# A change to a kernel

A Trainium2 kernel in raw Bass. Each change is traced through the code before it is run; then its result is given, and at the end why.

## The inputs

From the reference program:

~~~python
D_MODEL = 1024
BATCH = 1
SEQ = 2048
DEPTH = 1
DEC_BATCH = 1
DEC_SEQ = 32
PAST_LEN = 2048
CHUNK = 64
POOL_WINDOWS = (2, 4, 8, 16)
N_POOL_GROUPS = 4
POOL_GROUP_DIM = 128
POOL_WIDTH = N_POOL_GROUPS * POOL_GROUP_DIM
POOL_OUT_GROUP = D_MODEL // N_POOL_GROUPS
POOL_BUF = max(POOL_WINDOWS) - 1
N_HEADS = 8
N_KV_HEADS = 2
HEAD_DIM = 64
Q_GROUP = N_HEADS // N_KV_HEADS
ATTN_WIDTH = N_HEADS * HEAD_DIM
KV_WIDTH = N_KV_HEADS * HEAD_DIM
WINDOW = 128
WINDOW_CHUNKS = WINDOW // CHUNK
ROPE_DIM = HEAD_DIM // 4
ROPE_THETA = 500000.0
D_FF = 4 * D_MODEL
RMS_EPS = 1e-6
IN_WIDTH = POOL_WIDTH + ATTN_WIDTH + 2 * KV_WIDTH + 2 * D_MODEL
kernel_name = "hybrid_pool_swa_sink_streaming_step"
_drawn_inputs = setup_inputs
def setup_inputs(seed: int = 0) -> dict:
    key = jax.random.key(seed)
    ks = jax.random.split(key, 20)
    f32 = jnp.float32
    kv_buf = min(WINDOW, PAST_LEN)
    n = lambda k, s, sc: jax.random.normal(k, s, f32) * sc
    return {
        "x_prompt": n(ks[0], (BATCH, SEQ, D_MODEL), 1.0),
        "x_sample": n(ks[1], (DEC_BATCH, DEC_SEQ, D_MODEL), 1.0),
        "cache_k": n(ks[2], (DEPTH, DEC_BATCH, kv_buf, N_KV_HEADS, HEAD_DIM), 1.0),
        "cache_v": n(ks[3], (DEPTH, DEC_BATCH, kv_buf, N_KV_HEADS, HEAD_DIM), 1.0),
        "state_pool": n(ks[4], (DEPTH, DEC_BATCH, POOL_BUF, POOL_WIDTH), 1.0),
        "norm_mix": 1.0 + n(ks[5], (DEPTH, D_MODEL), 0.02),
        "w_in": n(ks[6], (DEPTH, D_MODEL, IN_WIDTH), D_MODEL ** -0.5),
        "sinks": n(ks[7], (DEPTH, N_HEADS), 0.5),
        "w_pool": n(ks[8], (DEPTH, N_POOL_GROUPS, POOL_GROUP_DIM, POOL_OUT_GROUP), POOL_GROUP_DIM ** -0.5),
        "pool_scale": 1.0 + n(ks[9], (DEPTH, D_MODEL), 0.02),
        "w_attn_up": n(ks[10], (DEPTH, ATTN_WIDTH, D_MODEL), ATTN_WIDTH ** -0.5),
        "w_out": n(ks[11], (DEPTH, D_MODEL, D_MODEL), D_MODEL ** -0.5),
        "norm_mlp": 1.0 + n(ks[12], (DEPTH, D_MODEL), 0.02),
        "w_up": n(ks[13], (DEPTH, D_MODEL, D_FF), D_MODEL ** -0.5),
        "w_down": n(ks[14], (DEPTH, D_FF, D_MODEL), D_FF ** -0.5),
        "norm_final": 1.0 + n(ks[15], (D_MODEL,), 0.02),
    }
def setup_inputs(seed=0):
    import zlib
    import numpy as np
    out = dict(_drawn_inputs(seed))
    spreads = {}
    factors = {'sinks': 8.0, 'pool_scale': 6.159, 'norm_mlp': 3.367, 'norm_final': 2.844}
    for name, (base, spread) in spreads.items():
        noise = np.random.default_rng([zlib.crc32(name.encode()), seed]).standard_normal(out[name].shape)
        drawn = base * np.exp(spread * noise) if base else spread * noise
        out[name] = __import__('jax').numpy.asarray(drawn.astype(out[name].dtype))
    for name, factor in factors.items():
        out[name] = (out[name] * factor).astype(out[name].dtype)
    return out
~~~

## The kernel

This version passes the check below. Parts that the changes do not touch are left out, as marked.

~~~python
from contextlib import ExitStack
import numpy as np
import concourse.bass as bass
from concourse import mybir
F32 = mybir.dt.float32
F32R = mybir.dt.float32r
ALU = mybir.AluOpType
ACT = mybir.ActivationFunctionType
AX = mybir.AxisListType.X
P = 128
D = 1024
KD = D // P
SEQ, DEC = 2048, 32
TB = 512
NB = SEQ // TB
# ... lines 16 to 19 left out
NJ = 4
# ... lines 21 to 28 left out
CMAX = TB + DEC
# ... lines 30 to 56 left out
WS = CMAX // 2
SB = NB - 1
QW = 4 * P
PAIRS = 4
# ... lines 61 to 86 left out
def build(nc, x_blocks, x_last, weights, consts, vectors, tables, state_s, kcache_t, vcache, kold, vold,
          y_blocks, y_last, k_new, v_new, p_new, k_old_out, v_old_out, ks_new, vs_new, ps_new):
    with ExitStack() as ctx:
        def sem(name):
            return ctx.enter_context(nc.semaphore(name))
        class Signal:
            def __init__(self, name, items):
                self.sem = sem(name)
                self.count = {item: n + 1 for n, item in enumerate(items)}
        def cols(b):
            return CMAX if b == SB else TB
# ... lines 98 to 100 left out
        def region(size):
            at = top[0]
            top[0] = at + (size + 31) // 32 * 32
            return at
        def place(name, shape, at, dt=F32):
            return nc.alloc_sbuf_tensor_at(name, shape, dt, offset=at)
        def own(name, shape, dt=F32):
            return place(name, shape, region(4 * int(np.prod(shape[1:]))), dt)
        n7_bytes = 7 * PAIRS * HT * 4
        n_bytes = KD * CMAX * 4
        hT = own("hT", [P, KD, CMAX])
        at_x = region(KD * CMAX * 4)
# ... lines 113 to 123 stand in the diff
        columns = own("columns", [P, 7, 4])
        carry, carry_s, state = (own(n, [P, G, 16]) for n in ("carry", "carry_s", "state"))
        assert top[0] <= 229344
        nH, nL = place("nH", [P, KD, CMAX], at_n, F32R), place("nL", [P, KD, CMAX], at_n + n_bytes, F32R)
        n_tail = at_n + 2 * n_bytes
        rope = place("rope", [P, 2, CMAX], n_tail)
        qbuf = place("qbuf", [P, NJ * CMAX], n_tail + 8 * CMAX)
        pr = place("pr", [P, 2, 4 * P], n_tail + 24 * CMAX)
        prT = place("prT", [P, 2, 4 * P], n_tail + 24 * CMAX + 4096)
        n7H, n7L = (place(f"n7{x}", [P, 7, PAIRS, HT], at_n + i * n7_bytes, F32R) for i, x in enumerate("HL"))
        midH, midL = place("midH", [P, KD, CMAX], at_m, F32R), place("midL", [P, KD, CMAX], at_m + n_bytes, F32R)
        m_tail = at_m + 2 * n_bytes
        attH, attL = (place(f"att{x}", [P, NJ, CMAX], m_tail + i * 16 * CMAX, F32R) for i, x in enumerate("HL"))
        vA = place("vA", [P, NT, P], m_tail + 32 * CMAX)
        vS = place("vS", [KEYS_S, P], m_tail + 32 * CMAX + 2048)
        kcT = place("kcT", [P, CH], m_tail + 32 * CMAX + 2560)
        m7H, m7L = (place(f"m7{x}", [P, 7, PAIRS, HT], at_m + i * n7_bytes, F32R) for i, x in enumerate("HL"))
        last_bytes = 7 * PAIRS * WS * 4
# ... lines 142 to 144 left out
        nlH, nlL = (place(f"nl{x}", [P, 7, PAIRS, WS], at_n_last + i * last_bytes, F32R) for i, x in enumerate("HL"))
        mlH, mlL = (place(f"ml{x}", [P, 7, PAIRS, WS], at_m_last + i * last_bytes, F32R) for i, x in enumerate("HL"))
        half_bytes = RING * QW * 4
        wring = place("wring", [P, RING, 2, QW], at_w, F32R)
        wm = [place(f"wm{h}", [P, 2, 2, WIDTH], at_w + h * half_bytes, F32R) for h in range(2)]
        xbs = [place(f"xb{h}", [P, 3, XWMAX], at_w + h * half_bytes) for h in range(2)]
        diffs = [place(f"diff{h}", [P, XWMAX], at_w + h * half_bytes + 12 * XWMAX) for h in range(2)]
# ... lines 152 to 157 stand in the diff
        fsq = place("fsq", [P, 4, WS], at_z)
        wsum = [place("wsum0", [P, 4, QW], m_tail), place("wsum1", [P, 4, QW], n_tail + 8 * CMAX)]
        wsplit = [place("wsplit0", [P, 3, 2, QW], m_tail + 4 * QW * 4, F32R),
                  place("wsplit1", [P, 3, 2, QW], at_w + half_bytes, F32R)]
# ... lines 162 to 175 left out
        auxA = ctx.enter_context(nc.psum_tensor("auxA", [P, 2, 512], F32))
        auxB = ctx.enter_context(nc.psum_tensor("auxB", [P, 2, 512], F32))
        def pview(t, b):
            return t[:, 0:2, 0:WS] if b == SB else t[:, 0:1, 0:TB]
        def sview(ap, b):
            return ap[:, 0:cols(b)].rearrange("p (s n) -> p s n", s=2 if b == SB else 1)
        def f(ap):
            return ap.bitcast(F32)
        def wide(b):
            return WS if b == SB else HT
# ... lines 186 to 193 left out
        def z(b, j, lo, hi, step=1):
# ... lines 195 to 204 left out
        y_out = [sem(f"y_out{i}") for i in range(KD // 2)]
# ... lines 206 to 216 left out
        blocks = range(NB)
        later = range(1, NB)
        norms = [("x", 0)]
        for b in blocks:
            norms += [("h", b)] + ([("x", b + 1)] if b + 1 < NB else []) + [("f", b)]
        def tile_at(kind, b, k):
            if kind == "x" or (kind, b) == ("h", 0):
                return k
            return ORD[k] if kind == "h" or b == 0 else FK[k]
# ... lines 226 to 231 stand in the diff
        s_nH = Signal("gained_high", [(*n, k) for n in plain for k in range(KD)])
        s_nL = Signal("gained_low", [(*n, k) for n in plain for k in range(KD)])
        s_rc, s_fc = sem("inverse_copied"), sem("half_inverse_copied")
        s_fl, s_fly = sem("last_tiles_gained"), sem("last_tiles_normed")
        s_tab = Signal("angles_scaled", [(b,) for b in blocks])
        s_y = Signal("y_normed", [(b, k) for b in blocks for k in range(KD)])
# ... lines 238 to 292 left out
        s_fsum, s_froot, s_fr = (Signal(f"half_{n}", [(0,), (1,)]) for n in ("squares_summed", "root_taken", "root_inverted"))
        s_fg = Signal("half_gained", [(GAINED_AT[k],) for k in sorted(GAINED_AT)])
        s_fy = Signal("first_half_normed", [(GAINED_AT[k],) for k in sorted(GAINED_AT)])
        def wait(eng, signal, *item):
            eng.wait_ge(signal.sem, signal.count[item])
# ... lines 298 to 354 left out
        def inverse(kind):
            return acc if kind == "f" else rms
        def squares_bank(kind, b):
            return (kind, b) not in (("x", 0), ("h", 0))
        def squares(kind, b, k):
            if (kind, b) == ("x", 0):
                return sview(hT[:, k, :], b)
            if (kind, b) == ("f", 0) and k > 0:
                return prod[k % 2][:, 1:2, :]
            if squares_bank(kind, b):
                return sview(acc, b) if k == 0 else pview(auxA, b) if b == SB else auxA[:, 1:2, :]
            return sview(sq[:, k % 2, :], b)
        def half(ap, side):
# ... lines 368 to 373 stand in the diff
            return half(acc, side) if m == 0 else fsq[:, square_place(side, m), :]
        block = ctx.enter_context(nc.Block())
        @block.sync
        def _(sp):
            def raw_place_free(*item):
                for before in raw_free[item]:
                    wait_split_low(sp, *before)
                    if before[0] == "plain":
                        wait(sp, s_S, before[2] // 2)
            def load_mixer_unit(b, i):
                raw_place_free("mix", b, i)
                w, slot = unit_width(i), raw_at["mix", b, i]
                sp.dma_start(raw[:, slot // 2, 0:w], weights[unit_row(b, i), :, 0:w]).then_inc(raw_in[slot], 16)
            def load_plain_unit(n):
                raw_place_free("plain", 0, n)
                slot = raw_at["plain", 0, n]
                sp.dma_start(raw[:, slot // 2, :], weights[plain_row(n), :, :]).then_inc(raw_in[slot], 16)
            def load_raw_token(b, t):
# ... lines 392 to 394 left out
                if r in (1, 2, 4):
                    tile, lo = (j + PAIRS, QW) if r == 4 else (j, (r - 1) * QW)
                    src = weights[mlp_row(ph // 2, ph % 2, tile), :, lo:lo + QW]
                else:
                    src = sums_d[ph * PAIRS + j, :, SUM[r], :]
                sp.dma_start(rawq[:, slot, :], src).then_inc(raw_in[slot], 16)
            def load_split_token(b, t):
                ph, (j, r) = t // NT7, pair_product(b, t)
                if t < 4:
                    wait(sp, s_pL, b, G - 1)
                else:
                    wait_product(sp, b, M_MLP - 2 + (t - 4) // 2)
                at = SPLIT_PHASES.index(ph) * PAIRS + j
                slot = ring_slot(b, t)
                sp.dma_start(f(wring[:, slot, :, :]), split_d[at, :, SUM[r], :, :]).then_inc(ring_in[slot], 16)
            def load_rope(b):
                if b > 0:
                    wait(sp, s_q, b - 1, NJ)
                sp.dma_start(rope[:, :, 0:cols(b)], tables[:, :, b * TB:b * TB + cols(b)]).then_inc(rope_in, 16)
            sp.dma_start(vec[:, :], vectors).then_inc(vec_in, 16)
            load_mixer_unit(0, 0)
            for k in range(KD):
                sp.dma_start(xT[:, k, 0:TB], x_blocks[0, :, k, :]).then_inc(x_first[k], 16)
            load_mixer_unit(0, 1)
            sp.dma_start(cst[:, :], consts).then_inc(const_in, 16)
# ... lines 420 to 422 left out
            sp.dma_start(state[:, :, :], state_s).then_inc(sample_in, 16)
            sp.dma_start(k_old_out, kold).then_inc(copy_out, 16)
            sp.dma_start(v_old_out, vold).then_inc(copy_out, 16)
# ... lines 426 to 429 left out
            for n in range(2 * KD * NQ):
                load_plain_unit(n)
                if n == 3:
                    wait(sp, s_h, 0, KD - 1)
                    sp.dma_start(xT[:, :, 0:TB], x_blocks[1, :, :, :]).then_inc(x_in, 16)
            for b in later:
                for i in range(RAW if b > 1 else 0, M_MLP):
                    load_mixer_unit(b, i)
                    if (b, i) == (SB, RAW):
                        wait_token(sp, b - 1, TOKENS - 1)
                        sp.dma_start(kcT[:, :], kcache_t).then_inc(sample_in, 16)
                        sp.dma_start(vS[DEC:KEYS_S, :], vcache).then_inc(sample_in, 16)
                if b == 1:
                    for s in range(2):
                        sp.wait_ge(set_out[s], set_count[PHASES * PAIRS - 2 + s])
                ahead = 0
                for t in range(-RING, TOKENS):
                    for r in raw_tokens(b, ahead, t + 14):
                        if b < SB and r >= TOKENS - NT7 + 21:
                            wait_token(sp, b, TOKENS - NT7 + 8)
# ... lines 450 to 453 left out
                    if b + 1 < NB and 0 <= t < NT7 and t % 3 == 2 and t // 3 < KD:
                        k = t // 3
                        if k == 0:
                            wait(sp, s_h, b, KD - 1)
                        src = x_last[:, k, :] if b + 1 == SB else x_blocks[b + 1, :, k, :]
                        sp.dma_start(xT[:, k, 0:cols(b + 1)], src).then_inc(x_in, 16)
                    if b + 1 < NB and t == TOKENS - NT7 + 13:
                        wait_token(sp, b, TOKENS - NT7 - 1)
                        load_rope(b + 1)
                    if b + 1 < NB and t in (TOKENS - 16, TOKENS - 12, TOKENS - 8, TOKENS - 4):
                        load_mixer_unit(b + 1, (t - TOKENS + 16) // 4)
            sp.wait_ge(copy_out, 32)
            for part in (0, 2, 1, 3):
# ... lines 467 to 472 stand in the diff
        def _(pe):
            def stream(out, b, lhs, rhs, first, last):
                for s, lo, hi in ((0, 0, WS), (1, WS, CMAX)) if b == SB else ((0, 0, TB),):
                    ins = nc.tensor.matmul(out[:, s, 0:hi - lo], lhs, rhs[:, lo:hi], start=first, stop=last)
                return ins
            def three(out, b, wslot, off, high, low, k, first, last):
                wh, wl = wslot[:, 0, off:off + P], wslot[:, 1, off:off + P]
                stream(out, b, wh, high[:, k, :], first, False)
                stream(out, b, wh, low[:, k, :], False, False)
                return stream(out, b, wl, high[:, k, :], False, last)
            def product(b, i, high, low, nk, before_k=None):
                wslot = wm[HALF[b]][:, i % 2]
                for k in range(nk):
                    if before_k:
                        before_k(k)
                    ins = three(prod[i % 2], b, wslot, k * P, high, low, k, k == 0, k == nk - 1)
# ... lines 489 to 502 left out
            def mixer_product(b, i):
                kind, m = PLAN[b][i]
                wait_split_low(pe, "mix", b, i)
                high, low, nk = {"ao": (attH, attL, NJ), "out": (midH, midL, KD)}.get(kind, (nH, nL, KD))
# ... lines 507 to 515 left out
                def before(k):
                    if i == 0:
                        wait(pe, s_nL, "x", b, k)
                    if i == M_OUT:
                        wait(pe, s_mL, b, k)
# ... lines 521 to 534 stand in the diff
            def sum_first_half():
                wait(pe, s_root, "h", SB)
                pe.wait_ge(s_fa.sem, s_fa.count[0, 7])
                nc.tensor.matmul(auxA[:, 0, 0:WS], ones[:, :], acc[:, 0:WS], start=True, stop=True).then_inc(s_fsum.sem, 1)
            def sum_second_half():
                wait(pe, s_fa, 1, 6)
                nc.tensor.matmul(auxA[:, 1, 0:WS], ones[:, :], acc[:, WS:CMAX], start=True, stop=False)
                wait(pe, s_fs, 1, 7)
                nc.tensor.matmul(auxA[:, 1, 0:WS], ones[:, :], half_square(1, 7), start=False, stop=True).then_inc(s_fsum.sem, 1)
            def transpose_v(b):
                wait(pe, s_vn, b)
                if b > 0:
                    wait(pe, s_root, "f", b - 1)
                else:
                    wait(pe, s_root, "x", b)
                    pe.wait_ge(const_in, 16)
                for t in range(NT):
                    ins = nc.tensor.transpose(auxA[:, 1, t * P:(t + 1) * P], work[:, 1, t * P:(t + 1) * P], ident)
                if b == SB:
                    ins = nc.tensor.transpose(auxA[0:DEC, 0, 0:P], work[:, 1, TB:CMAX], ident)
                ins.then_inc(s_vt.sem, 1)
            def scores(b, c):
# ... lines 557 to 563 left out
                for g in range(KV):
                    rows, bank = slice(g * HD, (g + 1) * HD), auxA[:, g, :]
# ... lines 566 to 647 left out
            def token(b, ph, k, kps):
# ... lines 649 to 682 left out
                high, low = m7(b) if down else n7(b)
                for kp in kps:
# ... lines 685 to 689 left out
                    xh, xl = high[:, QUAD[r], kp, :], low[:, QUAD[r], kp, :]
# ... lines 691 to 695 left out
            def phase(b, ph):
                every = (0, 1, 2, 3)
                if ph % 2:
                    for kps in ((0, 1), (2,), (3,)):
                        for k in range(6):
                            token(b, ph, k, kps)
# ... lines 702 to 708 stand in the diff
                        token(b, ph, k, (3,))
                else:
                    for k in range(6):
                        token(b, ph, k, every)
                    if ph == 2 and b + 1 < NB:
                        sum_squares("x", b + 1)
# ... lines 715 to 731 left out
        def _(act):
            def copy(out, in_, scale=1.0):
                return nc.scalar.activation(out, in_, ACT.Copy, scale=scale)
            def split_high(b, i):
                wait_raw(act, "mix", b, i)
                w = unit_width(i)
                copy(wm[HALF[b]][:, i % 2, 0, 0:w], raw[:, raw_at["mix", b, i] // 2, 0:w]).then_inc(w_high, 1)
            def split_high_plain(n):
                wait_raw(act, "plain", 0, n)
                copy(wm[0][:, n % 2, 0, :], raw[:, raw_at["plain", 0, n] // 2, :]).then_inc(w_high, 1)
            def split_high_token(b, t):
                wait_raw(act, "tok", b, t)
                copy(wring[:, ring_slot(b, t), 0, :], rawq[:, raw_at["tok", b, t], :]).then_inc(w_high, 1)
            def square(kind, b, k, src):
                at = norms.index((kind, b))
                if squares_bank(kind, b):
                    if k == 0:
                        wait(act, s_sum, *norms[at - 1])
                    if (kind, b, k) == ("f", 0, 0):
                        act.wait_ge(s_rc, 1)
                    if k >= 3 and (kind, b) == ("f", 0):
                        wait(act, s_acc, kind, b, k - 2)
                    elif k >= 2 and (kind, b) != ("f", 0):
                        wait(act, s_acc, kind, b, k - 1)
                elif at and k >= 2:
                    wait(act, s_acc, kind, b, max(1, k - 2))
                elif at:
# ... lines 759 to 764 stand in the diff
                nc.scalar.activation(sview(to, b), pview(auxA, b), ACT.Sqrt, bias=eps,
                                     scale=1.0 / D).then_inc(s_root.sem, 1)
            def gained_high(kind, b, k):
                src, gain = (xT, g_mix) if kind == "x" else (hT, g_mlp)
                copy(nH[:, k, 0:cols(b)], src[:, k, 0:cols(b)], gain[:, k:k + 1]).then_inc(s_nH.sem, 1)
            def exps(b, c):
                wait(act, s_negm, b, c)
                n, w = (KV, KEYS_S) if c == NC else (4, P)
                for i in range(n):
                    at = i % (n // KV) * w
                    nc.scalar.activation(pr[:, c % 2, i * w:(i + 1) * w], auxA[:, i * KV // n, at:at + w], ACT.Exp,
                                         bias=negm[:, i:i + 1], scale=SCALE, accum_out=rsum[:, i:i + 1])
                nc.scalar.activation(esink[:, 0:n], sinkd[:, 0:n], ACT.Exp).then_inc(s_exp.sem, 1)
            def copy_probs(b, c):
                wait(act, s_pt, b, c)
                if c == NC:
                    copy(prT[0:KEYS_S, 0, 0:2 * P], auxB[0:KEYS_S, 1, 0:2 * P]).then_inc(s_ptS.sem, 1)
                else:
                    copy(prT[:, c % 2, :], auxB[:, 1, :]).then_inc(s_ptS.sem, 1)
            def attn_high(b, c):
                wait(act, s_pv, b, c)
                w = DEC if c == NC else CH
                copy(attH[:, :, c * CH:c * CH + w],
                     auxB[:, 0, 0:NJ * w].rearrange("p (j n) -> p j n", j=NJ)).then_inc(s_aH.sem, 1)
            def merged_high(b, m):
                wait(act, s_mrg, b, m)
                copy(midH[:, m, 0:cols(b)], hT[:, m, 0:cols(b)], 0.5).then_inc(s_mH.sem, 1)
# ... lines 792 to 798 left out
            def store_y(b, part):
                wait(act, s_y, b, 2 * part + 1)
                ks = slice(2 * part, 2 * part + 2)
                dst = y_last[:, ks, :] if b == SB else y_blocks[b, :, ks, :]
                act.dma_start(dst, hT[:, ks, 0:cols(b)]).then_inc(y_out[part], 16)
            def gain_pair(b, m):
# ... lines 805 to 810 left out
                copy(to, halves(hT[:, m, 0:cols(b)]), g_mlp[:, m:m + 1]).then_inc(s_g.sem, 1)
            def gain_pair_high(b, m):
                j = m % PAIRS
                if m < PAIRS:
                    wait(act, s_gT1, b, j)
                    copy(n7(b)[0][:, 0:2, j, :], z(b, j, 1, 3)).then_inc(s_gH2.sem, 1)
                else:
                    wait(act, s_gT4, b, j)
                    copy(n7(b)[0][:, 2:7, j, :], z(b, j, 3, 8)).then_inc(s_gH5.sem, 1)
            def step(b, i):
# ... lines 821 to 830 left out
                if kind == "qkv" and m <= NJ:
                    if m >= 2:
                        wait(act, s_q, b, m - 2)
                    copy(sview(work[:, m % 2, :], b), pview(prod[i % 2], b)).then_inc(s_tmp.sem, 1)
# ... lines 835 to 869 left out
                if i == 6:
# ... lines 871 to 875 left out
                    copy(vA[:, :, :], auxA[:, 1, :].rearrange("p (t f) -> p t f", t=NT)).then_inc(s_vA.sem, 1)
# ... lines 877 to 896 left out
            def sums_high(p):
                st, split = p % 2, p // PAIRS in SPLIT_PHASES
                wait(act, s_S, p)
                if split:
                    copy(wsplit[st][:, :, 0, :], wsum[st][:, 0:3, :]).then_inc(s_SH.sem, 1)
# ... lines 902 to 930 left out
            def plain_down(q):
                for i in range(KD):
# ... lines 933 to 941 left out
                    if q == NQ - 1:
                        gained_high("x", 1, i)
                        if i == 0:
                            act.wait_ge(relu_done, hid(q, KD - 1))
                            wait(act, s_tab, 1)
                            copy(rms[:, 0:TB], acc[:, 0:TB]).then_inc(s_rc, 1)
# ... lines 948 to 955 left out
            def copy_p1(b, q, j):
# ... lines 957 to 962 left out
                copy(z(b, j, 1, 2), bank_a(b, j).unsqueeze(1)).then_inc(s_z1.sem, 1)
            def copy_p5(b, q, j):
                copy(z(b, j, 3, 4), bank_c(b, j).unsqueeze(1)).then_inc(s_z2.sem, 1)
            def copy_u2(b, q, j):
                copy(z(b, j, 0, 1), bank_a(b, j).unsqueeze(1)).then_inc(s_z0.sem, 1)
# ... lines 968 to 976 left out
            def high5(b, q, j):
                wait(act, s_T2, b, q, j)
                copy(m7(b)[0][:, 0:5, j, :], z(b, j, 1, 6)).then_inc(s_H5.sem, 1)
            def high2(b, q, j):
                wait(act, s_T4, b, q, j)
                copy(m7(b)[0][:, 5:7, j, :], z(b, j, 6, 8)).then_inc(s_H2.sem, 1)
# ... lines 983 to 987 left out
            def up_step(b, q, k):
# ... lines 989 to 1005 left out
                    copy_p5(b, q, 3)
                if k == 20:
                    copy_u2(b, q, 2)
# ... lines 1009 to 1014 stand in the diff
                    square_z01(b, q, 0)
                if k == 11:
                    square_z2(b, q, 0)
# ... lines 1018 to 1044 left out
            def square_half(side, m):
                j = m % PAIRS
                if m == 0:
                    wait(act, s_sum, "h", SB)
# ... lines 1049 to 1060 left out
                nc.scalar.activation(half_square(side, m), half(hT[:, m, :], side), ACT.Square).then_inc(s_fs.sem, 1)
            def gain_half(m):
                copy(half(hT[:, m, :], 0), half(hT[:, m, :], 0), g_fin[:, m:m + 1]).then_inc(s_fg.sem, 1)
            def root_half(side):
                act.wait_ge(s_fsum.sem, s_fsum.count[side,])
# ... lines 1066 to 1071 left out
            def down_step(b, q, k):
# ... lines 1073 to 1079 left out
                if b + 1 < NB:
# ... lines 1081 to 1101 left out
                act.wait_ge(x_first[k], 16)
                gained_high("x", 0, k)
            split_high(0, 1)
            for k in range(KD):
# ... lines 1106 to 1111 stand in the diff
                    root("h", 0)
                    sums_high(0)
                    for q in range(NQ):
                        plain_up(q)
# ... lines 1116 to 1122 left out
                        wait_token(act, b, (2 * q + 1) * NT7 + k)
                        down_step(b, q, k)
            for m in LATE_TILES:
                copy(half(hT[:, m, :], 1), half(hT[:, m, :], 1), g_fin[:, m:m + 1]).then_inc(s_fl, 1)
# ... lines 1127 to 1133 stand in the diff
                act.wait_ge(y_out[part], 16 * NB + (32 if part == 2 else 16))
            act.wait_ge(kv_out, 64)
            act.wait_ge(pool_out, 32)
        @block.vector
        def _(dve):
            tt, stt = nc.vector.tensor_tensor, nc.vector.scalar_tensor_tensor
            chain = [0]
            def link(ins):
                chain[0] += 1
                ins.then_inc(vec_chain, 1)
                dve.wait_ge(vec_chain, chain[0])
            def low(out, x, high):
                return tt(out, x, f(high), ALU.subtract)
            def split_low(b, i):
                w, wslot = unit_width(i), wm[HALF[b]]
                dve.wait_ge(w_high, split_no["mix", b, i])
                low(wslot[:, i % 2, 1, 0:w], raw[:, raw_at["mix", b, i] // 2, 0:w], wslot[:, i % 2, 0, 0:w]).then_inc(w_low, 1)
            def split_low_plain(n):
                dve.wait_ge(w_high, split_no["plain", 0, n])
                low(wm[0][:, n % 2, 1, :], raw[:, raw_at["plain", 0, n] // 2, :], wm[0][:, n % 2, 0, :]).then_inc(w_low, 1)
            def split_low_token(b, t):
                dve.wait_ge(w_high, split_no["tok", b, t])
                slot = wring[:, ring_slot(b, t)]
                low(slot[:, 1, :], rawq[:, raw_at["tok", b, t], :], slot[:, 0, :]).then_inc(w_low, 1)
            def add_square(kind, b, k):
                wait(dve, s_sq, kind, b, k)
                total = sview(acc, b)
                if k == 1:
                    tt(total, squares(kind, b, 0), squares(kind, b, 1), ALU.add).then_inc(s_acc.sem, 1)
# ... lines 1163 to 1168 stand in the diff
                nc.vector.reciprocal(r, r).then_inc(s_r.sem, 1)
            def invert_part(kind, b, part):
                w = cols(b) // NT
                r = inverse(kind)[:, part * w:(part + 1) * w]
                wait(dve, s_root, kind, b)
# ... lines 1174 to 1176 left out
            def gained_low(kind, b, k):
                src, gain = (xT, g_mix) if kind == "x" else (hT, g_mlp)
                wait(dve, s_nH, kind, b, k)
                n = cols(b)
                stt(out=nL[:, k, 0:n], in0=src[:, k, 0:n], scalar=gain[:, k:k + 1], in1=f(nH[:, k, 0:n]),
                    op0=ALU.mult, op1=ALU.subtract).then_inc(s_nL.sem, 1)
            def scale_angles(b):
                dve.wait_ge(rope_in, 16 * (b + 1))
                wait(dve, s_r, "x", b)
                table = rope[:, :, 0:cols(b)]
                tt(table, table, (acc if b == 1 else rms)[:, 0:cols(b)].unsqueeze(1).to_broadcast([P, 2, cols(b)]),
                   ALU.mult).then_inc(s_tab.sem, 1)
            def final(b, k):
                stt(out=hT[:, k, 0:cols(b)], in0=hT[:, k, 0:cols(b)], scalar=g_fin[:, k:k + 1],
                    in1=acc[:, 0:cols(b)], op0=ALU.mult, op1=ALU.mult).then_inc(s_y.sem, 1)
            def rotate(b, i):
                n = cols(b)
# ... lines 1194 to 1268 left out
            def gain_pair(b, m):
                j, pos = m % PAIRS, ORD.index(m)
                wait(dve, s_g, b, m)
                if m < PAIRS:
# ... lines 1273 to 1279 left out
                    low(n7(b)[1][:, 0:2, j, :], z(b, j, 1, 3), n7(b)[0][:, 0:2, j, :]).then_inc(s_gL2.sem, 1)
# ... lines 1281 to 1295 left out
                low(n7(b)[1][:, 2:7, j, :], z(b, j, 3, 8), n7(b)[0][:, 2:7, j, :]).then_inc(s_gL5.sem, 1)
            def step(b, i):
# ... lines 1298 to 1302 left out
                if i == NJ + 1:
# ... lines 1304 to 1306 left out
                    tt(sview(v, b), pview(prod[i % 2], b), sview(rms, b), ALU.mult).then_inc(s_vn.sem, 1)
                if kind == "xp":
                    xp_out(b, m)
                if kind == "gp":
                    if b > 0:
                        dve.wait_ge(y_out[m // 2], 16 * b)
# ... lines 1313 to 1317 left out
                if kind == "out":
                    tt(sview(hT[:, m, :], b), sview(xT[:, m, :], b), pview(prod[i % 2], b), ALU.add).then_inc(s_h.sem, 1)
# ... lines 1320 to 1361 left out
            def sums_low(n):
                p = n // 2
                if n % 2 == 0 and p // PAIRS in SPLIT_PHASES:
                    wait(dve, s_SH, p)
                    low(wsplit[p % 2][:, :, 1, :], wsum[p % 2][:, 0:3, :], wsplit[p % 2][:, :, 0, :]).then_inc(s_SL.sem, 1)
# ... lines 1367 to 1371 left out
            def plain_up(q):
                for i in range(KD):
# ... lines 1374 to 1384 left out
                    low(midL[:, m, 0:TB], y, midH[:, m, 0:TB]).then_inc(hid_low, 1)
                    sums_low(n)
            def plain_down(q):
                for i in range(KD):
                    m, n = ORD[i], 16 * q + KD + i
                    wait_plain(dve, n)
                    tt(sview(hT[:, m, :], 0), sview(hT[:, m, :], 0), pview(prod[i % 2], 0), ALU.add).then_inc(down_added, 1)
# ... lines 1392 to 1415 left out
            def relu_z2(b, q, j):
                wait(dve, s_t2, b, q, j)
                stt(out=z(b, j, 3, 4), in0=z(b, j, 3, 4), scalar=0.0, in1=rms[:, 0:wide(b)].unsqueeze(1), op0=ALU.max,
                    op1=ALU.mult).then_inc(s_y2.sem, 1)
            def relu_z3(b, q, j):
                stt(out=z(b, j, 6, 7), in0=bank_a(b, j).unsqueeze(1), scalar=0.0, in1=rms[:, wide(b):cols(b)].unsqueeze(1), op0=ALU.max,
# ... lines 1422 to 1434 left out
            def low5(b, q, j):
                wait(dve, s_H5, b, q, j)
                low(m7(b)[1][:, 0:5, j, :], z(b, j, 1, 6), m7(b)[0][:, 0:5, j, :]).then_inc(s_L5.sem, 1)
            def low2(b, q, j):
                wait(dve, s_H2, b, q, j)
                low(m7(b)[1][:, 5:7, j, :], z(b, j, 6, 8), m7(b)[0][:, 5:7, j, :]).then_inc(s_L2.sem, 1)
            def weights_ahead(b, t):
# ... lines 1442 to 1447 stand in the diff
                    return
                if k == 7:
                    if q == 0:
                        wait(dve, s_r, "h", b)
# ... lines 1452 to 1513 left out
            def add_half_squares(side, m):
# ... lines 1515 to 1522 left out
                tt(total, total, half_square(side, m), ALU.add).then_inc(s_fa.sem, 1)
# ... lines 1524 to 1558 left out
            def down_step(b, q, k):
# ... lines 1560 to 1566 left out
                if q == 0 and b + 1 < NB and k % 3 == 0 and 1 < k // 3 <= KD:
# ... lines 1568 to 1570 left out
                if b + 1 < NB:
# ... lines 1572 to 1579 left out
                if b == SB:
                    for side, m in ADDED_AT.get(k, []):
                        add_half_squares(side, m)
                    if k == 23:
                        invert_first(0, WS // 2)
                    if k == 24:
                        invert_first(WS // 2, WS)
# ... lines 1587 to 1591 left out
            for k in range(KD):
                gained_low("x", 0, k)
            split_low(0, 1)
            for k in range(KD):
# ... lines 1596 to 1601 stand in the diff
                    invert("h", 0)
                    for q in range(NQ):
                        plain_up(q)
                        plain_down(q)
# ... lines 1606 to 1614 left out
            nc.vector.reciprocal(half(acc, 1), half(acc, 1)).then_inc(s_fr.sem, 1)
            dve.wait_ge(s_fr.sem, s_fr.count[1,])
            for k in range(KD - len(LATE_TILES)):
                if k == 1:
                    dve.wait_ge(s_fc, 1)
                right = half(hT[:, k, :], 1)
                stt(out=right, in0=right, scalar=g_fin[:, k:k + 1], in1=auxA[:, 0, 0:WS] if k else half(acc, 1),
                    op0=ALU.mult, op1=ALU.mult).then_inc(s_y.sem, 1)
        @block.gpsimd
        def _(pool):
            tt = nc.gpsimd.tensor_tensor
            def link(ins):
                chain[0] += 1
                ins.then_inc(pool_chain, 1)
                pool.wait_ge(pool_chain, chain[0])
            def sum_weights(p):
# ... lines 1631 to 1636 left out
                a11, a12 = raw[:, first, 0:QW], raw[:, first, QW:2 * QW]
                a21, a22 = raw[:, second, 0:QW], raw[:, second, QW:2 * QW]
                link(tt(s[:, 2, :], a11, a21, ALU.subtract))
                link(tt(s[:, 1, :], s[:, 2, :], a22, ALU.subtract))
                tt(s[:, 0, :], s[:, 1, :], a11, ALU.subtract)
                tt(s[:, 3, :], a12, s[:, 1, :], ALU.add).then_inc(s_S.sem, 1)
            chain = [0]
            link(nc.gpsimd.memset(ones[:, :], 1.0))
            link(nc.gpsimd.memset(eps, EPS))
            link(nc.gpsimd.memset(k_before, 0.0))
            nc.gpsimd.memset(vB[CH:P, 0, :], 0.0).then_inc(start, 1)
            pool.wait_ge(start, 1)
            pool.wait_ge(const_in, 16)
            for b in blocks:
                if b == SB:
# ... lines 1652 to 1654 left out
                for g in range(G):
# ... lines 1656 to 1659 left out
                    link(nc.gpsimd.tensor_copy(x[:, 0:16], carry[:, g, :]) if b > 0 else nc.gpsimd.memset(x[:, 0:16], 0.0))
                    if b == SB:
                        link(nc.gpsimd.tensor_copy(x[:, XW:XW + 16], state[:, g, :]))
                        link(nc.gpsimd.tensor_copy(carry_s[:, g, :], x[:, XWMAX - 16:XWMAX]))
                    nc.gpsimd.tensor_copy(carry[:, g, :], x[:, XW - 16:XW]).then_inc(s_carry.sem, 1)
                    src = x
                    for s in range(g + 1):
                        lo, dst = 2 ** (s + 1) - 1, sq[:, s % 2, :]
                        link(tt(dst[:, lo:w], src[:, lo:w], src[:, lo - 2 ** s:w - 2 ** s], ALU.add))
                        src = dst
                    link(nc.gpsimd.tensor_scalar(diff[:, 16:w], src[:, 16:w], 1.0 / 2 ** (g + 1), None, ALU.mult))
                    if b == 0:
                        link(tt(diff[:, 16:32], src[:, 16:32], head_scale[:, g, :], ALU.mult))
# ... lines 1673 to 1675 left out
                    if b == SB:
                        ins = tt(midL[:, POOLED + g, TB:CMAX], diff[:, XWMAX - DEC:XWMAX], f(midH[:, POOLED + g, TB:CMAX]), ALU.subtract)
# ... lines 1678 to 1683 left out
            for k in sorted(GAINED_AT):
# ... lines 1685 to 1687 left out
                tt(left, left, half(acc, 0), ALU.mult).then_inc(s_fy.sem, 1)
            pool.wait_ge(s_fl, len(LATE_TILES))
            pool.wait_ge(s_fr.sem, s_fr.count[1,])
            for m in LATE_TILES:
                right = half(hT[:, m, :], 1)
                tt(right, right, half(acc, 1), ALU.mult).then_inc(s_fly, 1)
# ... lines 1694 to 1708 left out
def unit_layout(w_in, w_pool, w_attn_up, w_out, w_up, w_down):
# ... lines 1710 to 1712 left out
    def cols(at):
        return np.arange(at, at + P)
# ... lines 1715 to 1730 left out
    for kind, m in MIXER:
# ... lines 1732 to 1784 left out
~~~

## The check

Each version is built for the chip and then run in the instruction-level simulator with its race detector on. The run must end, and the outputs must be finite and agree with the reference within bounds. A version can fail by a data race, a semaphore race, a deadlock, NaN or inf, wrong values, a read of memory that it has not written, or a refusal by the build. The simulator fills memory that was never written with NaN and refuses most reads of bytes that still belong to an earlier tile. The race detector takes semaphore waits and drains, with what follows from them, as order. Queue order serves between TensorE's matmuls and transposes, except in the row-tile case below; on another engine it does not order a compute instruction's write after an earlier compute instruction's read, whatever the distance. It also counts as data races, when nothing orders them, two engines on one PSUM bank and 32-partition quadrant, reads included; two matmuls from different row tiles of one tiling mode into one bank and quadrant; and two Pool instructions in which different Q7 cores both read or both write the same 16 partitions, the cores being counted from each operand's start partition. A wait on an engine's compute instruction covers its earlier compute instructions. Most reads of SBUF or PSUM bytes last written under another tensor's name are refused, padding included.

## Change 1, to the kernel above

~~~diff
--- before.py
+++ after.py
@@ -113,11 +113,15 @@
         xT = place("xT", [P, KD, CMAX], at_x)
         at_m, at_n = region(2 * n7_bytes), region(2 * n7_bytes)
         at_w, at_r, at_z = region(RING * 2 * QW * 4), region(RAW * WIDTH * 4), region(2 * 8 * WS * 4)
-        rms, acc = own("rms", [P, CMAX]), own("acc", [P, CMAX])
+        at_rms, at_acc = region(4 * CMAX), region(4 * CMAX)
+        rms, acc = place("rms", [P, CMAX], at_rms), place("acc", [P, CMAX], at_acc)
+        h_total_high = place("h_total_high", [P, CMAX], at_rms, F32R)
+        total_low = place("total_low", [P, CMAX], at_acc, F32R)
         kT = own("kT", [P, 2 * K_HALF + DEC])
         vB = own("vB", [P, NT + 1, P])
         cst = own("cst", [P, P + G * 16])
-        ones = own("ones", [P, P])
+        at_ones = region(4 * P)
+        ones, ones_r = place("ones", [P, P], at_ones), place("ones_r", [P, P], at_ones, F32R)
         vec = own("vec", [P, 4 * KD + 6])
         nsink = own("nsink", [P, 6])
         eps_tile = own("eps", [P, 1])
@@ -152,6 +156,7 @@
         raw = place("raw", [P, RAW, WIDTH], at_r)
         rawq = place("rawq", [P, 2 * RAW, QW], at_r)
         work = place("work", [P, 3, CMAX], at_z)
+        f_total_high = place("f_total_high", [P, CMAX], at_z + 8 * CMAX, F32R)
         sq = place("sq", [P, 2, XWMAX], at_z + 12 * CMAX)
         zt = place("zt", [P, 2, 8, HT], at_z)
         zl = place("zl", [P, 2, 8, WS], at_z)
@@ -226,6 +231,8 @@
         s_sq = Signal("squared", [(*n, k) for n in norms for k in range(KD)])
         s_acc = Signal("squares_added", [(*n, k) for n in norms for k in range(1, KD)])
         s_sum = Signal("squares_summed", norms)
+        split_totals = [(kind, b) for kind, b in norms if (kind, b) in [("h", 1), ("h", 2), ("h", 3), ("f", 0), ("f", 1), ("f", 2)]]
+        s_th, s_tl = Signal("total_high", split_totals), Signal("total_low", split_totals)
         s_root = Signal("root_taken", norms)
         s_r = Signal("root_inverted", norms)
         plain = [("x", 0), ("h", 0)] + [("x", b) for b in later]
@@ -368,6 +375,8 @@
             return ap[:, side * WS:(side + 1) * WS]
         def square_place(side, m):
             return (squared.index((side, m)) - 3) % 4
+        def total_high(kind):
+            return h_total_high if kind == "h" else f_total_high
         def half_square(side, m):
             if (side, m) in ((1, 3), (1, 6)):
                 return auxA[:, 0, 0:WS]
@@ -467,6 +476,8 @@
                 wait(sp, s_fy, 2 * part + 1)
                 ks = slice(2 * part, 2 * part + 2)
                 sp.dma_start(y_last[:, ks, 0:WS], hT[:, ks, 0:WS]).then_inc(y_out[part], 16)
+            wait(sp, s_y, NB - 1, 3)
+            sp.dma_start(y_last[:, 2:4, WS:CMAX], hT[:, 2:4, WS:CMAX]).then_inc(y_out[1], 16)
             sp.wait_ge(s_fly, len(LATE_TILES))
             sp.dma_start(y_last[:, KD - 2:KD, WS:CMAX], hT[:, KD - 2:KD, WS:CMAX]).then_inc(y_out[KD // 2 - 1], 16)
         @block.tensor
@@ -521,14 +532,18 @@
                     if (b, i, k) == (0, 2, 0):
                         sum_squares("x", 0)
                     if b > 0 and (i, k) == (1, 0):
-                        sum_squares("f", b - 1)
+                        sum_split_squares("f", b - 1)
                 product(b, i, high, low, nk, before)
+            def sum_split_squares(kind, b):
+                wait(pe, s_tl, kind, b)
+                if kind == "f":
+                    wait(pe, s_root, "x", b + 1)
+                stream(auxA, b, ones_r[:, :], total_high(kind), True, False)
+                stream(auxA, b, ones_r[:, :], total_low, False, True).then_inc(s_sum.sem, 1)
             def sum_squares(kind, b):
                 wait(pe, s_acc, kind, b, KD - 1)
                 if (kind, b) == ("x", 0):
                     pe.wait_ge(start, 1)
-                if kind == "f" and b + 1 < NB:
-                    wait(pe, s_root, "x", b + 1)
                 if kind == "x" and b > 1:
                     wait(pe, s_root, "h", b - 1)
                 stream(auxA, b, ones[:, :], acc, True, True).then_inc(s_sum.sem, 1)
@@ -702,7 +717,7 @@
                 elif ph == 0:
                     for k in range(4):
                         token(b, ph, k, every)
-                    sum_squares("h", b)
+                    sum_split_squares("h", b)
                     for k in (4, 5):
                         token(b, ph, k, (0, 1, 2))
                     for k in (4, 5):
@@ -759,6 +774,9 @@
                     wait(act, s_acc, *norms[at - 1], KD - 1)
                 nc.scalar.activation(squares(kind, b, k), sview(src[:, tile_at(kind, b, k), :], b),
                                      ACT.Square).then_inc(s_sq.sem, 1)
+            def split_total_high(kind, b):
+                wait(act, s_acc, kind, b, KD - 1)
+                copy(total_high(kind)[:, 0:cols(b)], acc[:, 0:cols(b)]).then_inc(s_th.sem, 1)
             def root(kind, b):
                 wait(act, s_sum, kind, b)
                 to = acc if (kind, b) == ("x", 1) else inverse(kind)
@@ -1009,6 +1027,8 @@
                 if k == 22:
                     copy_u2(b, q, 3)
                 weights_ahead(b, 2 * q * NT7 + k)
+                if q == 0 and k == 1:
+                    split_total_high("h", b)
                 if q == 0 and k == 3:
                     root("h", b)
                 if k == 9:
@@ -1106,6 +1126,8 @@
                 square("x", 0, k, xT)
             act.wait_ge(start, 1)
             for b in blocks:
+                if b > 0:
+                    split_total_high("f", b - 1)
                 for i in range(M_MLP):
                     step(b, i)
                 if b == 0:
@@ -1127,7 +1149,7 @@
             root_half(1)
             act.wait_ge(s_fr.sem, s_fr.count[1,])
             copy(auxA[:, 0, 0:WS], half(acc, 1)).then_inc(s_fc, 1)
-            for lo, hi in ((0, 2), (2, 4), (4, 5), (5, 6)):
+            for lo, hi in ((0, 2), (4, 5), (5, 6)):
                 wait(act, s_y, NB - 1, hi - 1)
                 act.dma_start(y_last[:, lo:hi, WS:CMAX], hT[:, lo:hi, WS:CMAX]).then_inc(y_out[lo // 2], 16)
             for part in range(KD // 2):
@@ -1163,6 +1185,9 @@
                 elif k > 1:
                     wait(dve, s_acc, kind, b, k - 1)
                     tt(total, total, squares(kind, b, k), ALU.add).then_inc(s_acc.sem, 1)
+            def split_total_low(kind, b):
+                wait(dve, s_th, kind, b)
+                low(total_low[:, 0:cols(b)], acc[:, 0:cols(b)], total_high(kind)[:, 0:cols(b)]).then_inc(s_tl.sem, 1)
             def invert(kind, b):
                 r = (acc if (kind, b) == ("x", 1) else inverse(kind))[:, 0:cols(b)]
                 wait(dve, s_root, kind, b)
@@ -1442,6 +1467,8 @@
                 for n in raw_tokens(b, max(RING, t + RING - 1), t + RING):
                     split_low_token(b, n)
             def up_step(b, q, k):
+                if q == 0 and k == 2:
+                    split_total_low("h", b)
                 if q == 0 and k == 3:
                     weights_ahead(b, k)
                     invert("h", b)
@@ -1596,6 +1623,8 @@
                 add_square("x", 0, k)
             nc.vector.tensor_scalar(nsink[:, :], vec[:, 4 * KD:4 * KD + 6], -1.0, None, ALU.mult)
             for b in blocks:
+                if b > 0:
+                    split_total_low("f", b - 1)
                 for i in range(M_MLP):
                     step(b, i)
                 if b == 0:
~~~

### Trace

1. The hunks in order.
- `rms`, `acc` are placed at `at_rms`, `at_acc`; new F32R names `h_total_high` (over `rms`) and `total_low` (over `acc`).
- `ones` is placed at `at_ones`; new F32R name `ones_r` over the same bytes.
- `f_total_high` (F32R, [P, CMAX]) at `at_z + 8 * CMAX`.
- `split_totals` with signals `s_th`, `s_tl`.
- Helper `total_high(kind)`.
- SP gains the store of `y_last[:, 2:4, WS:CMAX]` on `y_out[1]`.
- PE: `sum_split_squares`, two streams into `auxA`; it replaces `sum_squares("f", b - 1)` and takes over the wait on `s_root("x", b + 1)`.
- PE: `sum_split_squares("h", b)` in phase 0.
- ACT: `split_total_high`, called at `q == 0, k == 1` and at the top of blocks 1 to 3.
- ACT: the pair `(2, 4)` leaves the final store loop.
- DVE: `split_total_low`, called at `q == 0, k == 2` and at the top of blocks 1 to 3.

2. Space. `own` was `place` over `region(4 * prod(shape[1:]))`. The new regions are 4·544 = 2176 bytes twice and 512 bytes, as before, so `top[0]` is unchanged. `work` is [P, 3, 544] fp32, rows of 2176 bytes; `at_z + 8 * 544 = at_z + 4352` is row 2, ending at `at_z + 6528`, where `sq` begins. Nothing grows or spills.

3. Signal counts. `norms` is x0, h0, x1, f0, h1, x2, f1, h2, x3, f2, h3, f3. Filtered: f0=1, h1=2, f1=3, h2=4, f2=5, h3=6. ACT issues f0 at the top of block 1, h1 in block 1's `up_step`, f1 at the top of block 2, then h2, f2, h3. DVE follows the same sequence. Each wait value matches one increment in one engine's order, so no semaphore race arises on `s_th` or `s_tl`. `s_sum` still receives one increment per norm, now on the last matmul of the second stream.

4. Can the new waits form a cycle? First use, f0: ACT waits `s_acc("f", 0, 7)`, copies, DVE waits `s_th` = 1, subtracts, PE waits `s_tl` = 1 at mixer product `(i, k) == (1, 0)` of block 1. PE formerly waited on the same `s_acc` value there. Whether DVE issues `add_square("f", b - 1, 7)` before the top of block b lies in lines left out. In the h case ACT reaches `k == 1` after token 1, DVE `k == 2` after its own earlier waits, and PE needs `s_tl` only after token 3. The printed lines show no cycle.

5. `h_total_high` over `rms`. ACT's copy writes these bytes under the new name for h1. Earlier readers of `rms` in block 1 include DVE's `tt(sview(v, b), ..., sview(rms, b), ALU.mult)`. The copy waits `s_acc("h", b, 7)`, a later DVE instruction, which covers DVE's earlier ones. PE reads the bytes as `h_total_high`, the name of the last write. `root("h", b)` then waits `s_sum` and writes `rms` under its own name before `invert` reads it. Ordered, and the names agree.

6. `f_total_high` over `work[:, 2]` and `zt`. ACT writes it after `s_acc("f", b - 1, 7)`; DVE reads it after `s_th`, PE after `s_tl`, both under the written name. Many of the earlier and later users of row 2 (in `rotate`, through `z`) are in lines left out.

7. `total_low` over `acc`. `low` expands to `tt(total_low, acc, f(total_high), ALU.subtract)`: in place, same shape and start, both inputs from partition 0. Is the write ordered after earlier reads of `acc`? ACT's copy is covered by `wait(dve, s_th, kind, b)`; DVE's last add is covered through ACT's wait on `s_acc`. The next write as `acc`: for f, `root` waits `s_sum`; for the next norm, `square` at `k == 0` waits `s_sum` of `norms[at - 1]`. After h1 that is x2's first square, waiting h1's sum. Both writers restore the name `acc` behind PE's read.

8. The removed wait. `sum_squares` loses `wait(pe, s_root, "x", b + 1)` for kind f; the new function holds it, and f3 is summed by `sum_first_half` and `sum_second_half`. The old wait on `s_acc` follows from `s_tl` through `s_th`. The protection of `auxA` is kept.

9. PSUM flags. For b < 3: `auxA[:, 0, 0:512]`, high with `start=True`, low with `start=False`. For b = 3 (h3): `WS` = 272; s = 0 goes to bank 0, s = 1 to bank 1, each started by the high stream and finished by the low one. The Trainium skill, "PSUM — Partial Sum Buffer", states that a first matmul clears written-bits over its own bank only, so the two groups leave each other alone. High plus low reproduces the total.

10. The moved store. SP waits `s_y(3, 3)`, the fourth of the six final DVE increments, the same item ACT waited on (`hi - 1` = 3). Part 1 is still incremented by 16 for blocks 0 to 2 (48), the left half (64) and the right half (80); ACT waits `16 * NB + 16` = 80, the full sum. SP's wait depends only on DVE's tail, which needs nothing from SP afterwards. The source columns `hT[:, 2:4, 272:544]` are written by DVE at k = 2, 3.

11. `ones_r`. Who writes these 512 bytes per partition under that name before the first read? The only printed writer is Pool's `link(nc.gpsimd.memset(ones[:, :], 1.0))`, and the diff leaves the Pool section untouched. `ones` and `ones_r` come from two separate `place` calls, that is two `alloc_sbuf_tensor_at` tensors at `at_ones`; `ones_r` is no bitcast view such as `f(ap)` gives. Lines left out of the old kernel cannot mention a name that the change introduces, and no hunk writes it. The first read is `stream(auxA, b, ones_r[:, :], total_high(kind), True, False)` for f0, at block 1's product `(1, 0)`. Ordering is sound, since PE waited `start` at x0. The bytes, however, were last written as `ones`, and the check refuses most reads of bytes last written under another tensor's name. Every other new alias in steps 5 to 7 is written under its own name first; this one never is.

12. Could the build stop it earlier? Both matmul operands are F32R in SBUF, like those in `three`; the output is fp32 PSUM, at most 512 columns. The moving operands come from ACT and DVE writes to F32R tensors. Whether the build objects to an F32R operand whose bytes came from an fp32 memset, the Trainium skill does not say, so this stays a lesser possibility.

13. Weighing. The read of `ones_r` in step 11 happens on every schedule, at the first call of `sum_split_squares`, early in block 1. The open points, a race on `work` row 2 in unseen lines and a build refusal, are only possible, and no printed line shows either. The run is expected to stop at that matmul with a refused read of bytes belonging to `ones`.

Verdict before the run: it reads memory that it has not written, or goes out of bounds (chance of passing: 10 in 100).

### Result

The version read memory that it had not written, or went out of bounds.

~~~text
RuntimeError: Attempt to read data for sbuf tensor ones_r_59 (id: 16) accessed memory that's potentially conflicting with
  - ones_58 (line 106, 
~~~

## Trying a fix

Step 11 found it: `ones_r_59` in the message is the name read, `ones_58` the other owner; the text is cut after "line 106,". The repair needs one tensor, written as F32R, with `ones` as its fp32 view. That adds no space; a separate tensor would.

~~~diff
--- before.py
+++ after.py
@@ -121,6 +121,6 @@
         vB = own("vB", [P, NT + 1, P])
         cst = own("cst", [P, P + G * 16])
-        at_ones = region(4 * P)
-        ones, ones_r = place("ones", [P, P], at_ones), place("ones_r", [P, P], at_ones, F32R)
+        ones_r = own("ones", [P, P], F32R)
+        ones = ones_r[:, :].bitcast(F32)
         vec = own("vec", [P, 4 * KD + 6])
         nsink = own("nsink", [P, 6])
@@ -1671,5 +1671,6 @@
                 tt(s[:, 3, :], a12, s[:, 1, :], ALU.add).then_inc(s_S.sem, 1)
             chain = [0]
-            link(nc.gpsimd.memset(ones[:, :], 1.0))
+            link(nc.gpsimd.memset(carry[:, 0, 0:1], 1.0))
+            link(nc.gpsimd.tensor_copy(ones_r[:, :], carry[:, 0, 0:1].to_broadcast([P, P])))
             link(nc.gpsimd.memset(eps, EPS))
             link(nc.gpsimd.memset(k_before, 0.0))
~~~

Both kinds of matmul now read one tensor, filled before `start` by a Pool copy with F32R output. The total stays at 512 bytes. `carry` is borrowed for one column; `link` orders the copy before its later rewrite, and its first printed read follows that rewrite. The broadcast copy is a small build risk. The larger risk is a second fault hidden by the first, likely a race on row 2 of `work` in left-out lines. Passing is somewhat favoured. Chance of passing: 62 in 100.

The patched version passed the check.

The pass confirms that one tensor name for writer and readers satisfies the check. The patch only quiets it, since PE gets the same ones as before (the patched version was not run on a chip). "written as F32R" is not shown to be needed. The price is one Pool copy and a borrowed column of `carry`. The forecast's race on `work` row 2 was a guess at left-out lines; none was reported.

## Why change 1 failed

The deciding rule comes from the check's description: most reads of bytes last written under another tensor's name are refused. Equal bytes and sound order do not lift it. Before the change `ones` was a single tensor, written and read under that one name.

By the code, only the checker objects. The failing version and the patched one both leave the value 1.0 in a region of the same size and place, and `pe.wait_ge(start, 1)` orders the write before PE's reads in both. A chip run of either version: not run.

The trace in hindsight. Step 11 decided it. Step 3's "one increment per norm" for `s_sum` is too wide: the printed sums of f3 increment `s_fsum`. Its "now on the last matmul of the second stream" holds only for the six split totals, since `sum_squares` still has a single stream. Step 7 names `square` for the next norm after each h. After h3 the printed code is `square_half`, which waits `s_sum` of h3 itself at `m == 0`, so the order holds there too.

Steps 4 and 6 rested on left-out lines and said so. Step 10 took "six final DVE increments" from the store loops, since `LATE_TILES` is not printed.

The result settles the build question of step 12: the failing version was built and stopped at a read. The trace's doubt about `work` row 2 concerns `f_total_high`, which the patched version keeps, so the pass shows that the race detector has no objection there. The same pass shows no deadlock from the waits of step 4 in the simulator. The message does not confirm that the refused read is the one for f0.

To carry over. When a change places a second tensor name over existing bytes to get another dtype, check that the last write to those bytes before each read is under the name that the read uses. A constant that is filled once and read in both dtypes needs a single tensor, with a bitcast view such as `f(ap)` for the other dtype.
